# A change to a kernel

A Trainium2 kernel in raw Bass. Each change is traced through the code before it is run; then its result is given, and at the end why.

## The inputs

From the reference program:

~~~python
D_MODEL = 2048
BATCH = 1
SEQ = 256
DEPTH = 1
CHUNK = 64
D_MIX = D_MODEL
NORM_EPS = 1e-6
DSA_WIDTH = D_MIX // 2
DSA_HEAD_DIM = 128
DSA_HEADS = DSA_WIDTH // DSA_HEAD_DIM
IDX_HEADS = 16
IDX_DIM = 64
TOPK_MAX = 256
ROPE_THETA = 10000.0
RWKV_WIDTH = D_MIX - DSA_WIDTH
RWKV_HEAD_DIM = 64
RWKV_HEADS = RWKV_WIDTH // RWKV_HEAD_DIM
DECAY_LORA = 64
AICL_LORA = 64
GATE_LORA = 160
GN_EPS = 64e-5
N_GROUPS = 4
EXPERTS_PER_GROUP = 4
N_EXPERTS = N_GROUPS * EXPERTS_PER_GROUP
TOP_K_IN_GROUP = 2
D_EXPERT = 512
DSA_SPLITS = (DSA_WIDTH, DSA_WIDTH, DSA_WIDTH, IDX_HEADS * IDX_DIM, IDX_DIM, IDX_HEADS)
RWKV_SPLITS = (RWKV_WIDTH, DECAY_LORA, RWKV_WIDTH, RWKV_WIDTH, AICL_LORA, GATE_LORA)
DSA_COLS = sum(DSA_SPLITS)
RWKV_COLS = sum(RWKV_SPLITS)
IN_COLS = DSA_COLS + RWKV_COLS
MIX_WIDTH = D_MODEL // 2
N_BRANCHES = 3
EPS = 1e-6
CHUNK_2 = 128
GM_WIDTH = MIX_WIDTH
GM_GROUP_CH = 128
GM_GROUPS = GM_WIDTH // GM_GROUP_CH
S5_WIDTH = MIX_WIDTH
S5_GROUP_CH = 16
def setup_inputs(seed=0):
    out = dict(first_inputs(seed))
    for name, value in second_inputs(seed + 1).items():
        if name != "x":
            out[name + "_2"] = value
    return out
def setup_inputs(seed=0):
    import zlib
    import numpy as np
    out = dict(_drawn_inputs(seed))
    spreads = {}
    factors = {'q_gain': 6.494,
     'k_gain': 8.0,
     'k_k': 24.227,
     'ln_x_w': 16.124,
     'ln_x_b': 24.054,
     'b_route_group': 8.0,
     'b_route_expert': 29.539,
     'b_gate_2': 7.335,
     'gm_norm_g_2': 43.128,
     's5_lambda_re_2': 64.0,
     's5_lambda_im_2': 50.304,
     's5_log_dt_2': 51.856,
     's5_b_re_2': 64.0,
     's5_b_im_2': 64.0,
     's5_c_re_2': 64.0,
     's5_c_im_2': 64.0,
     's5_b_glu_2': 200.0,
     'g_ffn': 4.439,
     'gm_b_s_2': 19.545,
     's5_w_glu_2': 17.887,
     'norm1_g_2': 4.545,
     's5_d_2': 3.271,
     'norm2_g_2': 8.0}
    for name, (base, spread) in spreads.items():
        noise = np.random.default_rng([zlib.crc32(name.encode()), seed]).standard_normal(out[name].shape)
        drawn = base * np.exp(spread * noise) if base else spread * noise
        out[name] = __import__('jax').numpy.asarray(drawn.astype(out[name].dtype))
    for name, factor in factors.items():
        out[name] = (out[name] * factor).astype(out[name].dtype)
    return out
~~~

## The kernel

This version passes the check below. Parts that the changes do not touch are left out, as marked.

~~~python
from contextlib import ExitStack
import numpy as np
import concourse.bass as bass
from concourse import mybir
F32 = mybir.dt.float32
F32R = mybir.dt.float32r
ALU = mybir.AluOpType
ACT = mybir.ActivationFunctionType
AX_X = mybir.AxisListType.X
P = 128
T = 256
D = 2048
KT = D // P
MIX = D // 2
MT = MIX // P
# ... lines 16 to 24 left out
RING = 4
WORK = 27600
PIECE = 2 * UNIT
BANKS = 4
S5_TILES = 32
NEG = -1.0e30
DECAY = float(np.exp(-0.5))
MOE_UNITS = 12
TILES = 3
def expert_tiles(r):
    return TT if r == 0 else 1
HALF = P // 2
LAST = NG - 1
# ... lines 38 to 42 left out
    for before, x in zip(experts, experts[1:]):
# ... lines 44 to 58 left out
MOE_ORDER = moe_order()
# ... lines 60 to 66 left out
    taken, turned, place, before = [0] * BANKS, 0, {}, {}
# ... lines 68 to 80 left out
    for at, (r, j, w, k) in enumerate(MOE_ORDER):
# ... lines 82 to 85 left out
        if at in TURNED_AT:
            x = TURNED_AT[at]
            before[x] = turned
            tiles(*x, "T")
            turned += expert_tiles(x[0])
    for n in range(4):
        for tt in range(TT):
# ... lines 93 to 99 left out
    first, uses = {}, {}
    for name, n, taken in SECTIONS:
        first[name], uses[name] = u, use
# ... lines 103 to 105 left out
U0, B0, UNITS = offsets()
MOE_SLOTS = (4, 5, 0, 1, 2, 3)
def slot(u):
    return MOE_SLOTS[(u - U0["moe"]) % len(MOE_SLOTS)] if U0["moe"] <= u < U0["p2"] else u % RING
def loads(u):
    n = u - U0["moe"]
    if n < 0:
        return u // RING + 1
    if u < U0["p2"]:
        return n // len(MOE_SLOTS) + 1 + (U0["moe"] // RING if slot(u) < RING else 0)
    moe = U0["p2"] - U0["moe"]
    return u // RING + 1 - moe // RING + moe // len(MOE_SLOTS)
R_HOT, R_GROUP, R_EXPERT, R_ORDER, R_KEY, R_DONE = 7, 8, 13, 20, 25, 53
VEC = {}
# ... lines 120 to 171 left out
        self.sem, self.number, self.taken = sem, {step: n + 1 for n, step in enumerate(order)}, 0
# ... lines 173 to 178 left out
S5_FIRST, S5_END = 21, 21 + 3 * MT
# ... lines 180 to 225 left out
def build(nc, A, out):
    ctx = ExitStack()
    with ctx:
        def sb(name, shape):
            return ctx.enter_context(nc.sbuf_tensor(name, shape, F32))
        def sem(name):
            return ctx.enter_context(nc.semaphore(name))
        V = sb("V", [P, NV])
        RS = sb("RS", [P, T])
# ... lines 235 to 239 left out
        def split_memory(kind, suffix, pieces):
# ... lines 241 to 243 left out
            with ExitStack() as c:
                return [c.enter_context(nc.sbuf_tensor(n + suffix, shape, kind)) for n, shape in shapes]
        def split_places(kind, suffix, pieces):
# ... lines 247 to 249 left out
            with ExitStack() as c:
                return [c.enter_context(nc.sbuf_tensor(n + suffix, shape, kind)) for n, shape in shapes][6:]
        ring, HT, YT, XT, C, SQ, work = split_memory(F32, "", [WORK])
        ring_r, HT_r, YT_r, XT_r, C_r, SQ_r, *work_r = split_memory(F32R, "_r", [PIECE] * (WORK // PIECE) + [WORK % PIECE])
        _, XG = split_places(F32R, "_tokens", [2 * PIECE, TILES * PIECE])
        PG = ctx.enter_context(nc.psum_tensor("PG", [P, BANKS, 512], F32))
        PX = ctx.enter_context(nc.psum_tensor("PX", [P, 4, 512], F32))
        def con(name):
            return C[:, CON[name][0]:CON[name][1]]
        def vec(name, i=0):
            return V[:, VEC[name][0] + i:VEC[name][0] + i + 1]
        taken = [0]
        def area(n, at=None):
            if at is not None:
                taken[0] = at
            a = work[:, taken[0]:taken[0] + n]
            taken[0] += n
            assert taken[0] <= WORK, taken[0]
            return a
        def cube(a, n):
            return a.rearrange("p (a b) -> p a b", a=n)
        def rounded_floats(at, n):
            assert at % PIECE + n <= PIECE
            return work_r[at // PIECE][:, at % PIECE:at % PIECE + n]
        def rounded(at, n):
            return cube(rounded_floats(at, n * T), n)
# ... lines 276 to 282 stand in the diff
        hid_hi, hid_lo = sem("mlp_hidden_high"), sem("mlp_hidden_low")
        bank_free = [sem(f"bank_free{i}") for i in range(BANKS)]
# ... lines 285 to 292 left out
        dve_chain, act_chain = sem("dve_chain"), sem("act_chain")
# ... lines 294 to 306 left out
        g_out, g_hi = (sem("gathered_" + n) for n in ("tokens", "high"))
# ... lines 308 to 311 left out
        y_hi, y_lo = (sem("expert_out_" + n) for n in ("high", "low"))
        s_small = sem("smallest_scalar")
# ... lines 314 to 321 stand in the diff
            "outputs", "outputs_taken", "gelu"))
        pool_chain = sem("pool_chain")
# ... lines 324 to 328 left out
        c_zero, s_yb = sem("s5_zeroed"), sem("glu_out")
        DQ = cube(area(DSA_TILES * T, 0), DSA_TILES)
# ... lines 331 to 340 left out
        MBK = area(4 * T).rearrange("p (h tt a n) -> p h tt a n", h=2, tt=TT, a=2)
        MKK = area(4 * T).rearrange("p (h tt a n) -> p h tt a n", h=2, tt=TT, a=2)
# ... lines 343 to 345 left out
        ZP, ZT = area(P), area(P)
# ... lines 347 to 355 left out
        MSB = cube(area(16 * T), 16)
# ... lines 357 to 368 left out
        xt = XT[:, :, :].rearrange("p a t -> p (a t)")
# ... lines 370 to 380 left out
        H_HI, H_LO = rounded(0, KT), rounded(PIECE, KT)
# ... lines 382 to 407 left out
        S5IN = cube(area(MT * T, 0), MT)
        UV = cube(area(2 * MT * T), 2 * MT)
        QKV = cube(area(3 * MT * T), 3 * MT)
        gates_at = taken[0]
# ... lines 412 to 430 stand in the diff
        GVT = xt[:, 0:2048].rearrange("p (tt n) -> p tt n", tt=TT)
        AVT = xt[:, 2048:4096].rearrange("p (tt n) -> p tt n", tt=TT)
        SPAT = cube(area(MT * P, gates_at + 28 * T), MT)
        SPAT_B = area(MT * P)
        ZS, LN_, SP_, WW = (cube(area(2 * 384), 2) for _ in range(4))
        M_HI = rounded(gates_at, KT)
        HID = cube(area(KT * T, gates_at), KT)
        HID_LO, HID_HI = rounded(gates_at, KT), HT_r
        H2_HI, H2_LO = rounded(gates_at + 2 * KT * T, KT), rounded(gates_at + KT * T, KT)
# ... lines 440 to 452 stand in the diff
            return bank_free[use % BANKS]
        def times_taken(use):
            return use // BANKS + (MOE_TAKEN[use % BANKS] - max(MOE_TAKEN) if use >= B0["p2"] else 0)
        def wait_bank(eng, use, more=0):
            if use >= BANKS:
                eng.wait_ge(free_bank(use), times_taken(use) + more)
        def wait_taken(eng, use, more=0):
# ... lines 460 to 464 left out
        def wait_expert_bank(eng, *key):
            eng.wait_ge(expert_free(*key), B0["moe"] // BANKS + MOE_PLACE[key][1])
        def wait_expert_taken(eng, *key):
            eng.wait_ge(expert_free(*key), B0["moe"] // BANKS + MOE_PLACE[key][1] + 1)
        ADDED = [B0["wo"], None, B0["wo2"], B0["mlp"] + 72 + KT]
        def added(eng, q, n, tt):
            if q == 1:
                wait_expert_taken(eng, "scatter", n, tt)
# ... lines 473 to 479 stand in the diff
            if h % 4 == 2:
                return rounded_floats(WORK - UNIT // 2, UNIT // 2)
# ... lines 482 to 485 left out
        def half_high(act, h):
            u, c = h // 2, slice(h % 2 * (UNIT // 2), (h % 2 + 1) * (UNIT // 2))
            act.wait_ge(slot_full[u % RING], 16 * (u // RING + 1))
            if h >= 4:
                act.wait_ge(unit_done if h % 2 else half_done, u - 1)
            act.activation(high_half(h), ring[:, u % RING, c], ACT.Copy).then_inc(w_hi, 1)
        def half_low(eng, h):
            u, c = h // 2, slice(h % 2 * (UNIT // 2), (h % 2 + 1) * (UNIT // 2))
            eng.wait_ge(w_hi, h + 1)
            eng.tensor_tensor(ring_r[:, u % RING, c], ring[:, u % RING, c], high_half(h).bitcast(F32),
                              ALU.subtract).then_inc(w_lo, 1)
# ... lines 497 to 512 left out
        def split_high(act, u, more=0, first=False):
            act.wait_ge(slot_full[slot(u)], 16 * loads(u) + more * 4)
            if not first:
                act.wait_ge(unit_done, u - 1 - (U0["moe"] + 2 <= u <= U0["p2"]) + more)
            for h in range(2):
                c = slice(h * UNIT // 2, (h + 1) * UNIT // 2)
                act.activation(w_high(u)[:, c], weights(u)[:, c], ACT.Copy).then_inc(w_hi, 1)
        def split_low(dve, u, more=0):
            for h in range(2):
                c = slice(h * UNIT // 2, (h + 1) * UNIT // 2)
                dve.wait_ge(w_hi, 2 * split_count(u) + h + 1 + more * 2)
                dve.tensor_tensor(w_low(u)[:, c], weights(u)[:, c], w_high(u)[:, c].bitcast(F32),
                                  ALU.subtract).then_inc(w_lo, 1)
# ... lines 526 to 533 left out
        def tile_high(act, q, k):
            weight, high, _ = PARTS[q]
# ... lines 536 to 547 left out
        def _(sp):
# ... lines 549 to 563 left out
            for n, (r, j, w, k) in enumerate(MOE_ORDER):
# ... lines 565 to 567 left out
                at = group[r] + (U0["moe"] + j * MOE_UNITS + "GUD".index(w) * 4 + k)
                if n > 1:
                    sp.wait_ge(unit_done, u + 1 - (RING if n < len(MOE_SLOTS) else len(MOE_SLOTS)))
                sp.dma_start(weights(u), A["weights"][bass.ds(at, 1), :, :].rearrange("o p n -> p (o n)")) \
                  .then_inc(slot_full[slot(u)], 16)
# ... lines 573 to 576 left out
                    sp.dma_start(out[tt * P:tt * P + P, n * 512:n * 512 + 512],
                                 OUT[:, tt, n * 512:n * 512 + 512]).then_inc(s_out, 16)
# ... lines 579 to 594 stand in the diff
                down = tiles == 4
                for t in range(1 if down else tiles):
                    if t % 2 == 0:
                        wait_bank(pe, use + t // 2, free)
                        if down:
                            wait_bank(pe, use + 1, free)
                    for n, k in enumerate(order):
                        if t == 0 and n == 0:
                            pe.wait_ge(w_lo, s + 1 if k == 0 else s + 2)
                        elif t == 0 and n == kts // 2:
                            pe.wait_ge(w_lo, s + 2)
                        if before and t == 0:
                            before(k)
                        for t_ in (range(tiles) if down else (t,)):
                            o = PG[:, (use + t_ // 2) % BANKS, (t_ % 2) * T:(t_ % 2) * T + T]
                            c = slice((k * tiles + t_) * P, (k * tiles + t_) * P + P)
                            wh, wl = w_high(u)[:, c], w_low(u)[:, c]
                            pe.matmul(o, wh, high[:, k, :], start=(n == 0 and not (down and t_ % 2)), stop=False,
                                      skip_group_check=True)
                            pe.matmul(o, wh, low[:, k, :], start=False, stop=False, skip_group_check=True)
                            last = pe.matmul(o, wl, high[:, k, :], start=False, stop=(n == kts - 1),
                                             skip_group_check=True)
                last.then_inc(unit_done, 1)
# ... lines 618 to 975 left out
            def expert_in(n, r, j, what, part):
# ... lines 977 to 981 left out
                for kk in range(4):
# ... lines 983 to 986 left out
                    for i in range(expert_tiles(r)):
# ... lines 988 to 990 left out
                        if r == LAST:
                            both = slots(r - 1)[:, k * P:k * P + P]
                            pe.matmul(o, both, wh, start=(k == 0), stop=False, skip_group_check=True)
                            mm = pe.matmul(o[0:HALF, :], both[:, 0:HALF], wl, start=False, stop=(k == KT - 1),
                                           skip_group_check=True)
# ... lines 996 to 1020 left out
            def expert_out(n, r, j, d):
# ... lines 1022 to 1032 left out
                for k in range(4):
# ... lines 1034 to 1036 left out
                    for i in range(expert_tiles(r)):
# ... lines 1038 to 1043 left out
                        first, last = k == 0 and (r == 0 or j == 0), k == 3 and (r == 0 or j == EPG - 1)
                        if r == LAST:
                            pe.matmul(o, HE_BOTH[:, k, :], wh, start=first, stop=False, skip_group_check=True)
                            mm = pe.matmul(o[0:HALF, :], HE_BOTH[:, k, 0:HALF], wl, start=False, stop=last,
                                           skip_group_check=True)
# ... lines 1049 to 1079 left out
                    expert_turn(*TURNED_AT[n])
            for n in range(4):
                scatter(n)
# ... lines 1083 to 1137 stand in the diff
                    for k in range(MT):
                        pe.wait_ge(g_sq, k + 1)
# ... lines 1140 to 1192 left out
            for j in range(4):
                split_unit(U0["glu"] + j, B0["glu"] + j, S5_HI, XT_r[:, MT:KT, :], kts=MT, tiles=2,
                           before=fours("s5", j == 0))
            for n in range(3):
                high, low = ((YA_HI, YA_LO), (YT_r[:, MT:KT, :], YT_r[:, 0:MT, :]), (YC_HI, YC_LO))[n]
                for j in range(8):
                    split_unit(U0["br"] + 8 * n + j, B0["br"] + 8 * n + j, high, low, kts=MT, tiles=2,
                               before=fours(("ya", "yb", "yc")[n], j == 0))
            for n in range(4):
                for part in range(4):
                    tokens_unit(U0["wo2"] + 4 * n + part, B0["wo2"] + TT * n, part, M_HI, HT_r, part == 0, part == 3,
                                before=None if n else lambda k: pe.wait_ge(x_lo, SPLIT_AT["merged"] + k // 4 + 1))
# ... lines 1205 to 1210 left out
            def block_of_hidden(i, first=False):
                u, use = U0["mlp"], B0["mlp"]
                for t in range(KT):
                    split_unit(u + t, use + t, H2_HI, H2_LO, more=i * 32, free=i * 6,
                               before=whole_input if first and t == 0 else None)
                for n in range(4):
                    for part in range(4):
                        tokens_unit(u + KT + 4 * n + part, use + KT + TT * n, part, HID_HI, HID_LO, part == 0,
                                    part == 3, more=i * 32, free=i * 6,
                                    before=None if n else lambda k: pe.wait_ge(hid_lo, i * KT + (k + 1)))
# ... lines 1221 to 1224 left out
        def _(act):
            n_chain = [0]
            def link(ins):
                n_chain[0] += 1
                ins.then_inc(act_chain, 1)
                act.wait_ge(act_chain, n_chain[0])
# ... lines 1231 to 1477 left out
            def after_unit(n):
                r, j, what, part = MOE_ORDER[n]
# ... lines 1480 to 1533 left out
            act.dma_start(S5B, A["s5_b"].rearrange("p (c i n) -> p c i n", c=2, i=S5_TILES)).then_inc(c_par, 16)
            act.dma_start(S5C, A["s5_c"].rearrange("p (c i n) -> p c i n", c=2, i=S5_TILES)).then_inc(c_par, 16)
            split_high(act, U0["p2"] + 1)
            v = lambda name: V[:, VEC[name][0]:VEC[name][1]]
# ... lines 1538 to 1545 stand in the diff
                   .then_inc(free_bank(use), 1)
                if n == 3:
                    act.wait_ge(c_dve, 1)
                    act.activation(S_MAG, S_LR, ACT.Exp)
                    act.activation(S_SIN, S_R, ACT.Sin)
                    act.activation(S_COS, S_R, ACT.Sin, scale=0.5).then_inc(c_act, 1)
                if n == 8:
                    act.wait_ge(c_par, 32)
                    act.wait_ge(c_zero, 1)
                    for c in range(2):
                        for h in range(2):
# ... lines 1557 to 1574 stand in the diff
                        if k >= 4:
                            act.wait_ge(g_sum, k - 3)
                        act.activation(SQ[:, k % 4, :], UV[:, MT + k, :], ACT.Square).then_inc(g_sq, 1)
                elif g == 1:
                    act.wait_ge(g_ms, 1)
                    act.activation(RS[:, :], RS[:, :], ACT.Sqrt).then_inc(g_rt, 1)
                elif g in (3, 4):
                    for q in range(4):
                        act.wait_ge(g_t, 4 * (g - 3) + q + 1)
                        dst = (GVT, AVT)[g - 3]
                        act.activation(dst[:, q // 2, 4 * P * (q % 2):4 * P * (q % 2) + 4 * P], PX[:, q, :],
                                       ACT.Copy).then_inc(g_tt, 1)
# ... lines 1587 to 1681 left out
        def _(dve):
            n_chain = [0]
            def link(ins):
                n_chain[0] += 1
                ins.then_inc(dve_chain, 1)
                dve.wait_ge(dve_chain, n_chain[0])
# ... lines 1688 to 1837 left out
                dve.tensor_tensor(Q_, DT, bc("ident"), ALU.add)
# ... lines 1839 to 2069 left out
                    dve.scalar_tensor_tensor(gathered(k, 1), g[:, 0:TILES - 1, :], vec("g_ffn", k),
                                             gathered(k)[:, 0:TILES - 1, :].bitcast(F32), ALU.mult, ALU.subtract)
                    both = slots(LAST - 1)[:, k * P:k * P + P]
                    dve.scalar_tensor_tensor(both[:, HALF:P], g[:, TILES - 1, 0:HALF], vec("g_ffn", k),
                                             both[:, 0:HALF].bitcast(F32), ALU.mult, ALU.subtract) \
# ... lines 2075 to 2104 left out
            def after_unit(n):
                r, j, what, part = MOE_ORDER[n]
# ... lines 2107 to 2134 left out
                            dve.tensor_tensor(HE_BOTH[:, :, HALF:P], cube(expert_bank(*x, "T", i), 4)[:, :, 0:HALF],
                                              HE_BOTH[:, :, 0:HALF].bitcast(F32), ALU.subtract) \
                               .then_inc(expert_free(*x, "T", i), 1)
                            continue
                        dve.tensor_tensor(HE_LO[x[0] > 0][:, i, :], expert_bank(*x, "T", i),
                                          HE_HI[x[0] > 0][:, i, :].bitcast(F32), ALU.subtract) \
# ... lines 2141 to 2162 left out
            for tt in range(TT):
                dve.tensor_scalar(DIAG[:, tt, :], con("ident"), RT[:, 1, tt:tt + 1], None, ALU.mult).then_inc(s_diag, 1)
# ... lines 2165 to 2167 left out
            def s5_angles():
# ... lines 2169 to 2174 left out
                link(ts(S_N, S_N, -12582912.0, None, ALU.add))
                src = S_TH
                for part in (6.28125, 0.0019350051879882812, 3.019915981956753e-07):
                    link(dve.scalar_tensor_tensor(S_R, S_N, -part, src, ALU.mult, ALU.add))
# ... lines 2179 to 2185 stand in the diff
                dve.wait_ge(c_act, 2)
# ... lines 2187 to 2192 stand in the diff
                link(tt(S_B, v("lam_im"), v("lam_im"), ALU.mult))
                link(tt(S_DEN, S_A, S_B, ALU.add))
                dve.reciprocal(S_DEN, S_DEN)
                tt(S_A, S_ABR, v("lam_re"), ALU.mult)
                link(tt(S_B, S_ABI, v("lam_im"), ALU.mult))
                link(tt(S_KR, S_A, S_B, ALU.add))
                tt(S_A, S_ABI, v("lam_re"), ALU.mult)
                link(tt(S_B, S_ABR, v("lam_im"), ALU.mult))
# ... lines 2201 to 2232 stand in the diff
                tt(x1, bu(1), er, ALU.mult)
                link(tt(t1, bu(0), ei, ALU.mult))
# ... lines 2235 to 2273 stand in the diff
            two = lambda a: a.rearrange("p (o n) -> p o n", o=1).to_broadcast([P, 2, P])
            def gate_event(g):
# ... lines 2276 to 2284 left out
                if g == 2:
                    dve.wait_ge(g_in, 32)
                    dve.tensor_scalar(NEGM, con("up_strict"), -NEG, NEG, ALU.mult, ALU.add)
                    dve.tensor_tensor(SPAT, SPAT, con("up_incl").rearrange("p (o n) -> p o n", o=1)
                                      .to_broadcast([P, MT, P]), ALU.mult).then_inc(g_in, 1)
# ... lines 2290 to 2359 left out
            def block_of_hidden(i, last=False):
                for n in range(2 * KT):
# ... lines 2362 to 2373 left out
                    if n % 4 == 3 and n >= KT:
# ... lines 2375 to 2380 left out
                        if last:
                            if q == 0:
                                dve.wait_ge(s_gfin, 16)
                            for tt in range(TT):
                                added(dve, 3, q, tt)
                                c = slice(q * 512, q * 512 + 512)
                                dve.tensor_tensor(FIN[:, tt, c], residual(tt, q), GFIN[:, c], ALU.mult).then_inc(s_fin, 1)
# ... lines 2388 to 2392 left out
            dve.reciprocal(RT[:, 3, :], RT[:, 3, :]).then_inc(s_diag, 1)
            dve.wait_ge(s_diag, TT + 1)
# ... lines 2395 to 2398 left out
        def _(pool):
            pool.wait_ge(free_bank(DSA_TAKEN), DSA_TAKEN // BANKS + 1)
            for r in range(25):
                pool.wait_ge(a_sq, 1) if r < 9 else pool.wait_ge(a_nrm, r - 8)
                if r >= 4:
# ... lines 2404 to 2414 stand in the diff
                ins.then_inc(pool_chain, 1)
# ... lines 2416 to 2422 stand in the diff
            def square():
                tt(sr, ar, ar, ALU.mult)
                tt(si, ai, ai, ALU.mult)
                link(tt(tmp, ar, ai, ALU.mult))
                tt(ar, sr, si, ALU.subtract)
# ... lines 2428 to 2440 stand in the diff
                    tt(t0, re[:, :, 0:m], wide(ar, m), ALU.mult)
                    link(tt(t1, im[:, :, 0:m], wide(ai, m), ALU.mult))
                    link(tt(re[:, :, m:2 * m], t0, t1, ALU.subtract))
# ... lines 2444 to 2466 stand in the diff
                        ins.then_inc(c_tab, 1)
DSA_COLS = (MIX, MIX, MIX, IDX_HEADS * 64, 64, IDX_HEADS)
# ... lines 2469 to 2476 left out
def lay_out(x):
# ... lines 2478 to 2480 left out
    q, k, v, qi, ki, wi, r, dw, kr, vr, da, dg = (w_in[:, a:b] for a, b in zip(edges[:-1], edges[1:]))
# ... lines 2482 to 2510 left out
    V = np.zeros((P, NV), np.float32)
# ... lines 2512 to 2543 left out
~~~

## The check

Each version is built for the chip and then run in the instruction-level simulator with its race detector on. The run must end, and the outputs must be finite and agree with the reference within bounds. A version can fail by a data race, a semaphore race, a deadlock, NaN or inf, wrong values, a read of memory that it has not written, or a refusal by the build. The simulator fills memory that was never written with NaN and refuses most reads of bytes that still belong to an earlier tile.

## Change 1, to the kernel above

~~~diff
--- before.py
+++ after.py
@@ -276,7 +276,6 @@
         slot_full = [sem(f"slot_full{i}") for i in range(len(MOE_SLOTS))]
         unit_done = sem("unit_done")
         w_hi, w_lo = sem("weights_high"), sem("weights_low")
-        late_lo = sem("late_inputs_low")
         s_spill, s_back = sem("residual_stored"), sem("residual_back")
         x_hi, x_lo = sem("inputs_high"), sem("inputs_low")
         he_hi = sem("expert_hidden_high")
@@ -314,8 +313,8 @@
         s_xtok, s_lgs = sem("tokens_in"), sem("route_logits_taken")
         r_sq, r_ms, r_rt, r_turn, h_hi, h_lo = ([sem(f"residual{q}_{n}") for q in range(4)] for n in (
             "squared", "mean_square", "root", "turned", "high", "low"))
-        s_diag, s_fin, s_gfin, s_whole = (sem(n) for n in (
-            "factors_on_diagonal", "final_weighted", "final_weights_in", "p2_inputs_whole"))
+        s_diag, s_fin, s_gfin = (sem(n) for n in (
+            "factors_on_diagonal", "final_weighted", "final_weights_in"))
         s_scaled = [sem(f"final_scaled{tt}") for tt in range(TT)]
         c_act, c_dve, c_par, c_turn, c_lb, c_cd, c_tab, c_bu, c_x, c_s, c_y, c_yd, c_g = (sem("s5_" + n) for n in (
             "act", "vector", "in", "turned", "turned_taken", "out_matrix", "table", "inputs", "rotated", "states",
@@ -412,19 +411,22 @@
         GT = cube(area(3 * KT * T), 3 * KT)
         W_HI2_AT = taken[0]
         area(UNIT)
-        (S_DT, S_TH, S_LR, S_N, S_R, S_MAG, S_SIN, S_COS, S_ABR, S_ABI, S_DEN, S_KR, S_KI, S_A, S_B) = (
-            area(S5_TILES) for _ in range(15))
+        (S_DT, S_TH, S_LR, S_N, S_R, S_MAG, S_SIN, S_COS, S_ABR, S_ABI, S_DEN, S_KR, S_KI, S_A, S_B,
+         S_LAR, S_MAG2, S_KR2, S_KI2) = (area(S5_TILES) for _ in range(19))
         PW = [area(S5_TILES) for _ in range(5)]
         NEGM = area(P)
         area(0, gates_at)
         LB = area(2 * MT * P).rearrange("p (c b n) -> p c b n", c=2, b=MT)
-        CD = area(2 * S5_TILES * 32).rearrange("p (c i n) -> p c i n", c=2, i=S5_TILES)
-        ROT = area(4 * 4 * T).rearrange("p (b c n) -> p b c n", b=2, c=2)
-        XR = area(2 * 4 * T).rearrange("p (c n) -> p c n", c=2)
-        BBD = XR[:, :, :].rearrange("p c n -> p (c n)").rearrange("p (c i n) -> p c i n", c=2, i=S5_TILES)
-        TR = area(2 * 4 * T).rearrange("p (c n) -> p c n", c=2)
-        S5B = TR[:, 0, :].rearrange("p (c i n) -> p c i n", c=2, i=S5_TILES)
-        S5C = TR[:, 1, :].rearrange("p (c i n) -> p c i n", c=2, i=S5_TILES)
+        by_tile = lambda a: a.rearrange("p (c i n) -> p c i n", c=2, i=S5_TILES)
+        lab, cd, cda, rot, xr, tr = (area(n) for n in (2048, 2048, 2048, 2048, 1024, 1024))
+        LAB = lab.rearrange("p (c b n) -> p c b n", c=2, b=MT)
+        CD, CDA = by_tile(cd), by_tile(cda)
+        ROT = rot.rearrange("p (b c n) -> p b c n", b=2, c=2)
+        BBD, BBD2 = by_tile(lab), by_tile(rot)
+        S5B, S5C = by_tile(xr), by_tile(tr)
+        X_RE, X_IM = xr[:, 0:512], (xr[:, 512:1024], xt[:, 3072:3584])
+        T_RE, T_IM = (tr[:, 0:512], xt[:, 2560:3072]), tr[:, 512:1024]
+        CBT = xt[:, 3840:4096].rearrange("p (b n) -> p b n", b=MT)
         POW = xt[:, 0:2048].rearrange("p (f c i n) -> p f c i n", f=2, c=2, i=S5_TILES)
         PT2 = xt[:, 2048:4096].rearrange("p (c n) -> p c n", c=2)
         PB = PT2[:, :, :].rearrange("p c n -> p (c n)").rearrange("p (c n) -> p c n", c=4)
@@ -440,13 +442,12 @@
         GFIN, FIN = area(D, 0), cube(area(TT * D), TT)
         OUT = yt.rearrange("p (tt n) -> p tt n", tt=TT)
         S5_HI = rounded(4 * MT * T, MT)
-        P2_LO = rounded(4 * MT * T, KT)
         YA_LO, YA_HI = rounded(MT * T, MT), rounded(2 * MT * T, MT)
         YC_LO, YC_HI = rounded(3 * MT * T, MT), rounded(0, MT)
         YB = YT[:, 0:MT, :]
         SQF = SQ[:, :, :].rearrange("p a t -> p (a t)")
         DIAG = RS[:, :].rearrange("p (tt n) -> p tt n", tt=TT)
-        PARTS = [(("g_ffn", H_HI, H_LO)), ("norm1", YT_r, P2_LO), ("norm2", H2_HI, H2_LO)]
+        PARTS = [(("g_ffn", H_HI, H_LO)), ("norm1", YT_r, HT_r), ("norm2", H2_HI, H2_LO)]
         block = ctx.enter_context(nc.Block())
         spill = nc.dram_tensor("residual", (P, TT, D), F32, kind="Internal").ap()
         def free_bank(use):
@@ -473,7 +474,7 @@
             else:
                 wait_taken(eng, ADDED[q] + TT * n + tt)
         def split_count(u):
-            return u if u < U0["p2"] + S5_FIRST else u - (S5_END - S5_FIRST)
+            return u
         def high_half(h):
             if h % 4 < 2:
                 return yt_r[:, h % 4 * (UNIT // 2):(h % 4 + 1) * (UNIT // 2)]
@@ -579,16 +580,6 @@
             sp.wait_ge(s_out, 128)
         @block.tensor
         def _(pe):
-            def unit(u, use, x, kts=KT, tiles=1, full=0, free=0):
-                pe.wait_ge(slot_full[slot(u)], 16 * loads(u) + full)
-                for t in range(tiles):
-                    if t % 2 == 0:
-                        wait_bank(pe, use + t // 2, free)
-                    for k in range(kts):
-                        last = pe.matmul(PG[:, (use + t // 2) % BANKS, (t % 2) * T:(t % 2) * T + T],
-                                         ring[:, u % RING, (k * tiles + t) * P:(k * tiles + t) * P + P],
-                                         x[:, k, :], start=(k == 0), stop=(k == kts - 1))
-                last.then_inc(unit_done, 1)
             def split_unit(u, use, high, low, kts=KT, tiles=1, more=0, free=0, before=None, order=None):
                 s = 2 * split_count(u) + 2 * more
                 order = order or range(kts)
@@ -1083,55 +1074,82 @@
             pe.wait_ge(s_diag, TT)
             for n in range(4):
                 turn(1, n, scaled=True)
+            def s5_turn(n, matrix):
+                pe.wait_ge(c_dve, 2 + n)
+                if n:
+                    pe.wait_ge(c_lb, 4)
+                for q in range(4):
+                    for m in range(4):
+                        b = 4 * (q % 2) + m
+                        mm = pe.transpose(PX[:, q, m * P:m * P + P],
+                                          matrix[:, q // 2, 4 * b:4 * b + 4, :].rearrange("p i n -> p (i n)"),
+                                          con("ident"))
+                mm.then_inc(c_turn, 1)
+            def s5_direct():
+                pe.wait_ge(c_cd, 4)
+                pe.wait_ge(c_lb, 4)
+                for b in range(MT):
+                    for c in range(2):
+                        for i in range(4):
+                            mm = pe.matmul(PX[32 * i:32 * i + 32, 3, 32 * b:32 * b + 32], BBD[:, c, 4 * b + i, :],
+                                           CD[:, c, 4 * b + i, :], start=(c == 0), stop=(c == 1))
+                mm.then_inc(c_turn, 1)
+            def tokens(a, odd):
+                return a.rearrange("p (k o) -> p k o", o=2)[:, :, odd]
             def s5_inputs(b):
-                if b:
-                    pe.wait_ge(c_yd, b)
-                else:
-                    pe.wait_ge(c_lb, 4)
+                if b >= 2:
+                    pe.wait_ge(c_yd, b - 1)
+                if b == 0:
+                    pe.wait_ge(c_lb, 9)
                     wait_taken(pe, B0["p2"] + 7)
-                for i in range(4):
-                    rows = slice(32 * i, 32 * i + 32)
-                    for c in range(2):
-                        mm = pe.matmul(PX[:, i, c * T:c * T + T], LB[rows, c, b, :], S5IN[rows, b, :],
-                                       start=True, stop=True)
+                for c in range(2):
+                    for odd, matrix in ((1, LB), (0, LAB)):
+                        for i in (0, 2, 1, 3):
+                            rows = slice(32 * i, 32 * i + 32)
+                            at = i % 2 * T + c * P
+                            mm = pe.matmul(PX[:, 2 * (b % 2) + i // 2, at:at + P], matrix[rows, c, b, :],
+                                           tokens(S5IN[rows, b, :], odd), start=(odd == 1), stop=(odd == 0),
+                                           skip_group_check=True)
                 mm.then_inc(c_bu, 1)
             def s5_outputs(b):
                 if b == 0:
-                    pe.wait_ge(c_cd, 4)
+                    pe.wait_ge(c_dve, 4)
                 pe.wait_ge(c_s, b + 1)
+                bank = 2 * (b % 2)
                 for i in range(4):
-                    for c in range(2):
-                        s = (TR[:, 0, :], XR[:, 1, :])[c]
-                        mm = pe.matmul(PX[32 * i:32 * i + 32, 0, 0:T], CD[:, c, 4 * b + i, :], s[:, i * T:i * T + T],
-                                       start=(c == 0), stop=(c == 1))
+                    rows = slice(32 * i, 32 * i + 32)
+                    pe.matmul(PX[rows, bank, 0:P], CBT[rows, b, :], tokens(S5IN[rows, b, :], 0), start=True, stop=False,
+                              skip_group_check=True)
+                for c in range(2):
+                    x = (T_RE, X_IM)[c][b % 2]
+                    for i in range(4):
+                        rows = slice(32 * i, 32 * i + 32)
+                        pe.matmul(PX[rows, bank, 1:P], CDA[:, c, 4 * b + i, :], x[:, i * P:i * P + P - 1], start=False,
+                                  stop=(c == 1), skip_group_check=True)
+                for c in range(2):
+                    x = (T_RE, X_IM)[c][b % 2]
+                    for i in range(4):
+                        rows = slice(32 * i, 32 * i + 32)
+                        mm = pe.matmul(PX[rows, bank, P:2 * P], CD[:, c, 4 * b + i, :], x[:, i * P:i * P + P],
+                                       start=(c == 0), stop=(c == 1), skip_group_check=True)
                 mm.then_inc(c_y, 1)
             for n in range(48):
-                if n < S5_FIRST:
-                    split_unit(U0["p2"] + n, B0["p2"] + n, YT_r, P2_LO, before=None if n else
-                               lambda k: pe.wait_ge(h_lo[1], k + 1))
-                elif n >= S5_END:
-                    split_unit(U0["p2"] + n, B0["p2"] + n, YT_r, HT_r, before=None if n > S5_END else
-                               lambda k: pe.wait_ge(late_lo, k // 4 + 1) if k % 4 == 0 else None)
-                else:
-                    if n == S5_FIRST:
-                        pe.wait_ge(s_whole, 4)
-                    unit(U0["p2"] + n, B0["p2"] + n, HT)
-                if n == S5_FIRST - 2:
-                    pe.wait_ge(c_dve, 2)
-                    for q in range(4):
-                        for m in range(4):
-                            b = 4 * (q % 2) + m
-                            mm = pe.transpose(PX[:, q, m * P:m * P + P],
-                                              BBD[:, q // 2, 4 * b:4 * b + 4, :].rearrange("p i n -> p (i n)"),
-                                              con("ident"))
-                    mm.then_inc(c_turn, 1)
+                split_unit(U0["p2"] + n, B0["p2"] + n, YT_r, HT_r, before=None if n else
+                           lambda k: pe.wait_ge(h_lo[1], k + 1))
+                if n == 12:
+                    s5_turn(0, BBD)
+                if n == 14:
+                    s5_direct()
+                if n == 15:
+                    pe.wait_ge(c_lb, 5)
+                    s5_turn(1, BBD2)
                 if n == S5_FIRST - 1:
                     s5_inputs(0)
-                if S5_FIRST <= n < S5_END and (n - S5_FIRST) % 3 == 2:
-                    b = (n - S5_FIRST) // 3
-                    s5_outputs(b)
-                    if b + 1 < MT:
-                        s5_inputs(b + 1)
+                b, part = (n - S5_FIRST) // 3, (n - S5_FIRST) % 3
+                if S5_FIRST + 3 <= n <= S5_END and part == 0:
+                    s5_outputs(b - 1)
+                if S5_FIRST <= n < S5_END - 3 and part == 2:
+                    s5_inputs(b + 1)
             def gate_event(g):
                 if g == 1:
                     pe.wait_ge(c_yd, MT)
@@ -1538,8 +1556,7 @@
             act.activation(S_DT, v("log_dt"), ACT.Exp).then_inc(c_act, 1)
             for n in range(48):
                 u, use = U0["p2"] + n, B0["p2"] + n
-                if n + 2 < S5_FIRST or n >= S5_END:
-                    split_high(act, u + 2)
+                split_high(act, u + 2)
                 act.wait_ge(unit_done, u + 1)
                 dst = S5IN[:, n, :] if n < 8 else UV[:, n - 8, :] if n < 24 else QKV[:, n - 24, :]
                 act.activation(dst, PG[:, use % BANKS, 0:T], ACT.Gelu_apprx_tanh if 8 <= n < 24 else ACT.Copy) \
@@ -1557,18 +1574,18 @@
                             act.activation(CD[64 * h:64 * h + 64, c, :, 16 * h:16 * h + 16],
                                            S5C[64 * h:64 * h + 64, c, :, :], ACT.Copy,
                                            scale=(1.0, -1.0)[c]).then_inc(c_cd, 1)
-                if n == S5_FIRST - 2:
-                    act.wait_ge(c_turn, 1)
+                if n in (12, 15):
+                    act.wait_ge(c_turn, 1 if n == 12 else 3)
                     for q in range(4):
-                        act.activation(LB[:, q // 2, 4 * (q % 2):4 * (q % 2) + 4, :],
+                        act.activation((LB if n == 12 else LAB)[:, q // 2, 4 * (q % 2):4 * (q % 2) + 4, :],
                                        PX[:, q, :].rearrange("p (m n) -> p m n", m=4), ACT.Copy).then_inc(c_lb, 1)
-                if S5_FIRST <= n < S5_END and (n - S5_FIRST) % 3 == 2:
-                    b = (n - S5_FIRST) // 3
+                if n == 14:
+                    act.wait_ge(c_turn, 2)
+                    act.activation(CBT, PX[:, 3, 0:T].rearrange("p (b n) -> p b n", b=MT), ACT.Copy).then_inc(c_lb, 1)
+                b = (n - S5_FIRST - 5) // 3
+                if b >= 0 and (n - S5_FIRST) % 3 == 2:
                     act.wait_ge(c_yd, b + 1)
                     act.activation(S5IN[:, b, :], S5IN[:, b, :], ACT.Gelu_apprx_tanh).then_inc(c_g, 1)
-                if n == S5_END - 2:
-                    for m in (0, 1):
-                        split_high(act, U0["p2"] + S5_END + m, first=True)
             def gate_event(g):
                 if g == 0:
                     for k in range(MT):
@@ -2179,7 +2196,9 @@
                     src = S_R
                 ts(S_R, S_R, 3.1415925, -3.1415925, ALU.min, ALU.max).then_inc(c_dve, 1)
                 dve.memset(CD, 0.0)
-                dve.memset(BBD, 0.0).then_inc(c_zero, 1)
+                dve.memset(CDA, 0.0)
+                dve.memset(BBD, 0.0)
+                dve.memset(BBD2, 0.0).then_inc(c_zero, 1)
             def s5_factors():
                 v = lambda name: V[:, VEC[name][0]:VEC[name][1]]
                 tt, ts = dve.tensor_tensor, dve.tensor_scalar
@@ -2187,6 +2206,8 @@
                 link(tt(S_COS, S_COS, S_COS, ALU.mult))
                 link(ts(S_COS, S_COS, -2.0, 1.0, ALU.mult, ALU.add))
                 tt(S_ABR, S_MAG, S_COS, ALU.mult)
+                tt(S_LAR, S_MAG, S_COS, ALU.mult)
+                tt(S_MAG2, S_MAG, S_MAG, ALU.mult)
                 link(tt(S_ABI, S_MAG, S_SIN, ALU.mult))
                 ts(S_ABR, S_ABR, -1.0, None, ALU.add)
                 tt(S_A, v("lam_re"), v("lam_re"), ALU.mult)
@@ -2201,32 +2222,59 @@
                 link(tt(S_KI, S_A, S_B, ALU.subtract))
                 tt(S_KR, S_KR, S_DEN, ALU.mult)
                 link(tt(S_KI, S_KI, S_DEN, ALU.mult))
-            def s5_input_matrix():
+                tt(S_A, S_KR, S_LAR, ALU.mult)
+                link(tt(S_B, S_KI, S_ABI, ALU.mult))
+                link(tt(S_KR2, S_A, S_B, ALU.subtract))
+                tt(S_A, S_KR, S_ABI, ALU.mult)
+                link(tt(S_B, S_KI, S_LAR, ALU.mult))
+                link(tt(S_KI2, S_A, S_B, ALU.add))
+            def s5_input_matrix(kr, ki, matrix):
                 tt = dve.tensor_tensor
                 dve.wait_ge(c_par, 32)
                 dve.wait_ge(c_zero, 1)
                 wide = lambda a: a.rearrange("p (i o) -> p i o", o=1).to_broadcast([P, S5_TILES, 16])
                 a4 = lambda n: PB[:, n, :].rearrange("p (i n) -> p i n", i=S5_TILES)
                 br, bi = S5B[:, 0, :, :], S5B[:, 1, :, :]
-                tt(a4(0), br, wide(S_KR), ALU.mult)
-                tt(a4(1), bi, wide(S_KI), ALU.mult)
-                tt(a4(2), bi, wide(S_KR), ALU.mult)
-                link(tt(a4(3), br, wide(S_KI), ALU.mult))
+                tt(a4(0), br, wide(kr), ALU.mult)
+                tt(a4(1), bi, wide(ki), ALU.mult)
+                tt(a4(2), bi, wide(kr), ALU.mult)
+                link(tt(a4(3), br, wide(ki), ALU.mult))
                 for h in range(2):
                     hs, cs = slice(64 * h, 64 * h + 64), slice(16 * h, 16 * h + 16)
-                    tt(BBD[hs, 0, :, cs], a4(0)[hs], a4(1)[hs], ALU.subtract)
-                    ins = tt(BBD[hs, 1, :, cs], a4(2)[hs], a4(3)[hs], ALU.add)
+                    tt(matrix[hs, 0, :, cs], a4(0)[hs], a4(1)[hs], ALU.subtract)
+                    ins = tt(matrix[hs, 1, :, cs], a4(2)[hs], a4(3)[hs], ALU.add)
                 ins.then_inc(c_dve, 1)
+            def s5_output_matrix():
+                tt = dve.tensor_tensor
+                wide = lambda a: a.rearrange("p (i o) -> p i o", o=1).to_broadcast([P, S5_TILES, 16])
+                a4 = lambda n: PB[:, n, :].rearrange("p (i n) -> p i n", i=S5_TILES)
+                cr, ci = S5C[:, 0, :, :], S5C[:, 1, :, :]
+                tt(a4(0), cr, wide(S_LAR), ALU.mult)
+                tt(a4(1), ci, wide(S_ABI), ALU.mult)
+                tt(a4(2), cr, wide(S_ABI), ALU.mult)
+                link(tt(a4(3), ci, wide(S_LAR), ALU.mult))
+                for h in range(2):
+                    hs, cs = slice(64 * h, 64 * h + 64), slice(16 * h, 16 * h + 16)
+                    tt(CDA[hs, 0, :, cs], a4(0)[hs], a4(1)[hs], ALU.subtract)
+                    ins = dve.scalar_tensor_tensor(CDA[hs, 1, :, cs], a4(2)[hs], -1.0, a4(3)[hs], ALU.mult, ALU.subtract)
+                ins.then_inc(c_dve, 1)
+            def s5_out(b):
+                dve.wait_ge(c_y, b + 1)
+                x = S5IN[:, b, :].rearrange("p (k o) -> p o k", o=2)
+                y = PX[:, 2 * (b % 2), 0:T].rearrange("p (o k) -> p o k", o=2)
+                dve.scalar_tensor_tensor(x, x, vec("s5_d", b), y, ALU.mult, ALU.add).then_inc(c_yd, 1)
             def s5_scan(b):
                 tt = dve.tensor_tensor
+                first = U0["p2"] + S5_FIRST + 3 * b
                 w = lambda a: a.rearrange("p (i t) -> p i t", i=4)
-                bu = lambda c: PX[:, :, c * T:c * T + T]
+                bu = lambda c: PX[:, 2 * (b % 2):2 * (b % 2) + 2, :].rearrange("p a n -> p (a n)") \
+                    .rearrange("p (i c k) -> p i c k", i=4, c=2)[:, :, c, :]
                 er, ei = w(ROT[:, b % 2, 0, :]), w(ROT[:, b % 2, 1, :])
-                x0, x1, t0, t1 = w(XR[:, 0, :]), w(XR[:, 1, :]), w(TR[:, 0, :]), w(TR[:, 1, :])
+                x0, x1, t0, t1 = w(X_RE), w(X_IM[b % 2]), w(T_RE[b % 2]), w(T_IM)
+                split_low(dve, first + 1)
                 dve.wait_ge(c_bu, b + 1)
                 dve.wait_ge(c_tab, b + 1)
                 if b == 0:
-                    dve.wait_ge(c_lb, 4)
                     dve.wait_ge(c_cd, 4)
                 tt(x0, bu(0), er, ALU.mult)
                 tt(t0, bu(1), ei, ALU.mult)
@@ -2235,39 +2283,41 @@
                 tt(x0, x0, t0, ALU.add)
                 tt(x1, x1, t1, ALU.subtract).then_inc(c_x, 1)
                 dve.wait_ge(c_x, b + 1)
-                for i in range(4):
-                    mag = S_MAG[:, 4 * b + i:4 * b + i + 1].to_broadcast([P, T])
-                    for x in (x0, x1):
-                        ins = dve.tensor_tensor_scan(x[:, i, :], mag, x[:, i, :], 0.0, ALU.mult, ALU.add)
-                link(ins)
+                def scans(tiles):
+                    for i in tiles:
+                        mag = S_MAG2[:, 4 * b + i:4 * b + i + 1].to_broadcast([P, P])
+                        for x in (x0, x1):
+                            ins = dve.tensor_tensor_scan(x[:, i, :], mag, x[:, i, :], 0.0, ALU.mult, ALU.add)
+                    return ins
+                scans((0, 1))
+                split_low(dve, first + 2)
+                if b:
+                    s5_out(b - 1)
+                link(scans((2, 3)))
                 tt(t0, x0, er, ALU.mult)
                 link(tt(t1, x1, ei, ALU.mult))
-                link(tt(t0, t0, t1, ALU.subtract))
-                tt(t1, x0, ei, ALU.mult)
+                split_low(dve, first + 3)
+                tt(t0, t0, t1, ALU.subtract)
                 link(tt(x1, x1, er, ALU.mult))
+                link(tt(t1, x0, ei, ALU.mult))
                 tt(x1, x1, t1, ALU.add).then_inc(c_s, 1)
-                if b == MT - 1:
-                    for m in (0, 1):
-                        split_low(dve, U0["p2"] + S5_END + m)
-                dve.wait_ge(c_y, b + 1)
-                dve.scalar_tensor_tensor(S5IN[:, b, :], S5IN[:, b, :], vec("s5_d", b), PX[:, 0, 0:T], ALU.mult,
-                                         ALU.add).then_inc(c_yd, 1)
             dve.wait_ge(s_spill, 64)
-            for n in range(S5_FIRST - 2):
+            for n in range(S5_FIRST - 1):
                 split_low(dve, U0["p2"] + n + 2)
                 if n == 1:
                     s5_angles()
                 if n == 5:
                     s5_factors()
-                if n == 9:
-                    s5_input_matrix()
+                if n == 6:
+                    s5_input_matrix(S_KR, S_KI, BBD)
+                if n == 7:
+                    s5_input_matrix(S_KR2, S_KI2, BBD2)
+                if n == 8:
+                    s5_output_matrix()
             for b in range(MT):
                 s5_scan(b)
-            dve.wait_ge(unit_done, U0["p2"] + S5_END)
-            for q in range(4):
-                c = slice(4 * q, 4 * q + 4)
-                dve.tensor_tensor(HT_r[:, c, :], HT[:, c, :], YT_r[:, c, :].bitcast(F32),
-                                  ALU.subtract).then_inc(late_lo, 1)
+            split_low(dve, U0["p2"] + S5_END + 1)
+            s5_out(MT - 1)
             for n in range(S5_END, 48):
                 split_low(dve, U0["p2"] + n + 2)
             diag = lambda a: a.rearrange("p (b n) -> p b n", b=3)[:, 0:3:2, :]
@@ -2404,11 +2454,6 @@
                     pool.wait_ge(a_rope, r - 3)
                 pool.tensor_tensor(ROPE_C[:, r % 4, :], DQ[:, r, :], con("cos64" if r < 9 else "cos128"),
                                    ALU.mult).then_inc(a_cos, 1)
-            for q in range(4):
-                c = slice(4 * q, 4 * q + 4)
-                pool.wait_ge(h_lo[1], 4 * q + 4)
-                pool.tensor_tensor(HT[:, c, :], YT_r[:, c, :].bitcast(F32), P2_LO[:, c, :].bitcast(F32),
-                                   ALU.add).then_inc(s_whole, 1)
             n_chain = [0]
             def link(ins):
                 n_chain[0] += 1
@@ -2416,7 +2461,7 @@
                 pool.wait_ge(pool_chain, n_chain[0])
             tt = pool.tensor_tensor
             pool.wait_ge(s_spill, 64)
-            pool.wait_ge(c_dve, 2)
+            pool.wait_ge(c_dve, 4)
             ar, ai, sr, si, tmp = PW
             p2 = [POW[:, f, c, :, :] for f in range(2) for c in range(2)]
             wide = lambda a, n: a.rearrange("p (i o) -> p i o", o=1).to_broadcast([P, S5_TILES, n])
@@ -2428,13 +2473,14 @@
                 link(tt(ai, tmp, tmp, ALU.add))
             link(pool.tensor_copy(ar, S_COS))
             link(pool.tensor_copy(ai, S_SIN))
+            square()
             for f in range(2):
                 re, im = POW[:, f, 0, :, :], POW[:, f, 1, :, :]
                 pool.memset(re[:, :, 0:1], 1.0)
                 link(pool.memset(im[:, :, 0:1], 0.0))
                 pool.tensor_copy(re[:, :, 1:2], ar.rearrange("p (i o) -> p i o", o=1))
                 link(pool.tensor_copy(im[:, :, 1:2], ai.rearrange("p (i o) -> p i o", o=1)))
-                for m in (2, 4, 8):
+                for m in (2, 4) if f else (2, 4, 8):
                     square()
                     t0 = PT2[:, 0, 0:S5_TILES * m].rearrange("p (i n) -> p i n", i=S5_TILES)
                     t1 = PT2[:, 1, 0:S5_TILES * m].rearrange("p (i n) -> p i n", i=S5_TILES)
@@ -2444,23 +2490,25 @@
                     tt(t0, re[:, :, 0:m], wide(ai, m), ALU.mult)
                     link(tt(t1, im[:, :, 0:m], wide(ar, m), ALU.mult))
                     link(tt(im[:, :, m:2 * m], t0, t1, ALU.add))
-                square()
+                if f == 0:
+                    square()
+            pool.wait_ge(c_turn, 3)
             for b in range(MT):
                 if b:
                     pool.wait_ge(c_tab, b)
                 for c in range(2):
                     for i in range(4):
                         i_ = 4 * b + i
-                        J = lambda k: POW[:, 0, k, i_, :].rearrange("p (o n) -> p o n", o=1).to_broadcast([P, 16, 16])
-                        F = lambda k: POW[:, 1, k, i_, :].rearrange("p (n o) -> p n o", o=1).to_broadcast([P, 16, 16])
-                        o = lambda a: a[:, i * T:i * T + T].rearrange("p (c j) -> p c j", c=16)
+                        J = lambda k: POW[:, 0, k, i_, :].rearrange("p (o n) -> p o n", o=1).to_broadcast([P, 8, 16])
+                        F = lambda k: POW[:, 1, k, i_, 0:8].rearrange("p (n o) -> p n o", o=1).to_broadcast([P, 8, 16])
+                        o = lambda a: a[:, i * P:i * P + P].rearrange("p (c j) -> p c j", c=8)
                         if b >= 2 and c == 0 and i == 0:
                             pool.wait_ge(c_s, b - 1)
                         tt(o(ROT[:, b % 2, c, :]), J(0), F(c), ALU.mult)
                         ins = tt(o(PT2[:, 0, :]), J(1), F(1 - c), ALU.mult)
                     link(ins)
                     r = ROT[:, b % 2, c, :]
-                    ins = tt(r, r, PT2[:, 0, :], ALU.subtract if c == 0 else ALU.add)
+                    ins = tt(r, r, PT2[:, 0, 0:512], ALU.subtract if c == 0 else ALU.add)
                     if c == 0:
                         link(ins)
                     else:
~~~

### Trace

1. The hunks in order:
 - Semaphores `late_lo` and `s_whole` go.
 - `S_LAR, S_MAG2, S_KR2, S_KI2` are added. The S5 buffers are laid out anew (`lab, cd, cda, rot, xr, tr`, and `CBT`, `X_IM[1]`, `T_RE[1]` in `xt`).
 - `P2_LO` goes, and `PARTS` norm1 low becomes `HT_r`. `split_count` becomes `u`, and the PE `unit` goes.
 - PE: `s5_turn`, `s5_direct`, and new `s5_inputs` and `s5_outputs` with even and odd tokens over two PX banks per b.
 - ACT: every unit is split; LB, CBT and LAB are copied at n=12, 14, 15; the gelu comes later.
 - DVE: new factors, matrices, `s5_out` and scans of 128 steps.
 - Pool: the sum into HT goes, the start waits for `c_dve` 4, and the rotation has 128 steps.

2. Space. `gates_at` is (8+16+24)·256 = 12288. The S5 block is LB 2048 + 4·2048 + 2·1024 = 12288, which fills exactly GT's span to 24576. Above it: UNIT (16·128 = 2048) gives 26624, 19·32 gives 27232, PW 160 gives 27392, NEGM 128 gives 27520. WORK is 27600 floats, so 80 floats (320 bytes) remain. It fits.

3. Aliases. BBD lies in `lab`, the bytes of LAB. Readers of BBD are `s5_turn(0)` and `s5_direct`. ACT writes LAB at n=15 after `act.wait_ge(c_turn, ... 3)`, and `c_turn` 3 comes from `s5_turn(1)`, later on the PE queue. BBD2 lies in `rot`; Pool writes ROT only after `pool.wait_ge(c_turn, 3)`. S5B and S5C lie in `xr` and `tr`; DVE itself reads them for the matrices, and ACT's read of S5C is closed by `dve.wait_ge(c_cd, 4)`.

4. PB and Pool's temporaries share `xt[2048:4096]`. Pool starts at `c_dve` 4, after `s5_output_matrix`. Pool's tables use PT2 columns 0:256 in each half, and its rotation uses 0:512 of half 0. CBT at 3840:4096 and `T_RE[1]` at 2560:3072 lie outside. `X_IM[1]` at 3072:3584 meets the table temporary, but scan 1 waits for `c_tab` 2, which comes after the tables. PB's own fourth part covers CBT; ACT writes CBT after unit 14, whose low weights DVE makes after n=8's matrix. Ordered.

5. Turn counts. n=12: `c_turn` 1, ACT adds 4 to `c_lb`. n=14: `s5_direct` waits for `c_lb` 4, `c_turn` 2, CBT copy makes `c_lb` 5. n=15: PE waits for 5 and for `c_dve` 3, `c_turn` 3, four copies make 9. `s5_inputs(0)` waits for 9. PX is free and both matrices exist.

6. Splits. The DVE pre-loop runs 20 trips, units 2 to 21. Scan 0 adds 22, 23, 24; a middle scan (b=3, first=30) adds 31 to 33; scan 7 adds 43 to 45. Then comes 46, then 47 to 49 from n=45..47. None is missing or doubled, which agrees with `split_count(u) = u`.

7. Could the queues lock? Unit 24 needs the low of 24, issued in scan 0 before `c_s`. PE's `s5_inputs(1)` follows unit 23, and `s5_outputs(0)` follows unit 24. Scan 1 splits 25 and 26 before `s5_out(0)` waits for `c_y` 1; ACT's high of 26 needs unit 25, which PE reaches once `c_s` 1 is given. ACT waits for `c_yd` 1 at n=26, after issuing the split of 28. Last: `s5_outputs(7)` follows unit 45, whose low scan 7 made; ACT waits for `c_yd` 8 at n=47. No cycle.

8. Bank reuse. `s5_inputs(2)` reuses banks 0 and 1 after `c_yd` 1, so after `s5_out(0)`. `s5_outputs(b)` overwrites bank `2 * (b % 2)` after `c_s` b+1, when `bu` has been read. `T_RE` and `X_IM` alternate, and scan b+2 is behind `c_y` b+1. `bu` unfolds to i·256 + c·128 over two banks, matching `at` and `i // 2`.

9. Do the written bits survive in `s5_inputs`? For b=0, c=0 the order on PE is:
 - odd=1: i=0 goes to bank 0, columns 0:128, start=True; i=2 to bank 1, 0:128, start; i=1 to bank 0, 256:384, start; i=3 to bank 1, 256:384, start.
 - odd=0: the same four outputs in that order, with start=False.
 Each output has 128 partitions (`matrix[rows, c, b, :]` has 128 columns), so it covers all four quadrants; `rows` only selects the contraction rows. The Trainium skill's PSUM page states that a `first_mm` matmul clears the bits of the whole 2 KiB bank over the quadrants it writes, and that a later matmul without it overwrites where the bit is clear. The start for i=1 therefore clears the bits of columns 0:128 that i=0 set. When i=0 comes back with LAB, its bits are clear, so LAB·u_even replaces LB·u_odd. Bank 1 does the same to i=2. Only i=1 and i=3 add up.

10. Does anything restore the bits between? Between the two halves stand only these matmuls. `skip_group_check=True` removes a check, not the clearing. For c=1 the pattern repeats at columns 128:256, losing i=0 and i=2 again; c=0's data stay but are already wrong. In `split_unit`, `start=(n == 0 and not (down and t_ % 2))` gives one start per bank for interleaved groups, which the new loop does not do. The fault recurs for every b.

11. `s5_outputs` for comparison: output i occupies quadrant i alone. CBT starts columns 0:128, CDA adds on 1:128, and only afterwards does CD start 128:256. Nothing accumulates in 0:128 after that clear, so this is sound. `s5_direct` closes each pair before the next start in the same quadrant, also sound.

12. A second question on `s5_inputs`: row tiles 0 and 1 now write the same bank and quadrants, where the old code gave each i its own bank. The PSUM page warns that different row tiles writing one bank at once collide. The order 0, 2, 1, 3 separates them by one matmul but no wait orders them. Whether the race detector models overlap inside the PE queue is not shown, so this is possible, not certain.

13. `HT_r` as the low input: the removed Pool sum was the writer that conflicted with it, and no HT rebuild remains. PE waits for `h_lo[1]` k+1. HT's earlier readers stand in left-out lines.

14. Weighing. The lost LB·u_odd term is certain on every schedule. It removes the odd token's term of every pair for half of the state tiles. The row-tile overlap is only possible. The forecast is a run that ends with finite, wrong outputs.

Verdict before the run: it gives wrong values (chance of passing: 7 in 100).

### Result

The version failed with a data race.

~~~text
RaceCondition: Single-core race (core 0)
WRITE(XT) without proper synchronization with prior op READ(XT) which is DVE instruction #1568, but this WRITE is only synchronized with DVE instructions through #1567.
Prior Instruction I-27666 : DVE TensorTensor wait:S[dve_chain]>=219 out=[dt.float32@work0_set+14336:[[27600, 64], [32, 32], [1, 16]]] in=[dt.float32@XT_set+2048:[[4096, 64], [1, 512]], dt.float32@XT_set+2560:[[4096, 64], [1, 512]]] op=AluOpType.subtract 
Current Instruction I-27676 : DVE TensorTensor wait:S[s5_zeroed]>=1 out=[dt.float32@XT_set+2048:[[4096, 128], [1, 512]]] in=[dt.float32@work0_set+22528:[[27600, 128], [1, 512]], dt.float32@work0_set+27168:[[27600, 128], [1, 32], [0, 16]]] op=AluOpType.mult 
~~~

## Trying a fix

The prior read is the `h == 0` subtract of `s5_input_matrix(S_KR, S_KI, BBD)`: it reads PB at XT 2048 and 2560 and writes BBD at 12288 + 2048 = 14336. The current write is the first multiply of the call for `BBD2`, whose scalar is `S_KR2` (26624 + 17·32 = 27168). Only `a4(3)` is linked; the closing reads signal `c_dve`, which DVE never awaits. The two added calls set this off. Each must wait for the preceding `c_dve` count, 2 or 3. The same slip: scan b overwrites the shared `T_IM` before the last add of scan b-1 is awaited, since `s5_out` moved later; `c_s` b supplies that order. Separately, step 9's repeated starts in `s5_inputs` would still lose terms, so each bank gets one start per `c`.

~~~diff
--- before.py
+++ after.py
@@ -1109,5 +1109,5 @@
                             at = i % 2 * T + c * P
                             mm = pe.matmul(PX[:, 2 * (b % 2) + i // 2, at:at + P], matrix[rows, c, b, :],
-                                           tokens(S5IN[rows, b, :], odd), start=(odd == 1), stop=(odd == 0),
+                                           tokens(S5IN[rows, b, :], odd), start=(odd == 1 and i % 2 == 0), stop=(odd == 0),
                                            skip_group_check=True)
                 mm.then_inc(c_bu, 1)
@@ -2273,4 +2273,6 @@
                 x0, x1, t0, t1 = w(X_RE), w(X_IM[b % 2]), w(T_RE[b % 2]), w(T_IM)
                 split_low(dve, first + 1)
+                if b:
+                    dve.wait_ge(c_s, b)
                 dve.wait_ge(c_bu, b + 1)
                 dve.wait_ge(c_tab, b + 1)
@@ -2312,6 +2314,8 @@
                     s5_input_matrix(S_KR, S_KI, BBD)
                 if n == 7:
+                    dve.wait_ge(c_dve, 2)
                     s5_input_matrix(S_KR2, S_KI2, BBD2)
                 if n == 8:
+                    dve.wait_ge(c_dve, 3)
                     s5_output_matrix()
             for b in range(MT):
~~~

The counts 2, 3 and b come from DVE instructions already issued, so the waits cannot lock. They close the PB and `T_IM` reuse. With starts only at i=0 and i=2, i=1 and i=3 overwrite on cleared bits and all four outputs then accumulate. No space changes. What remains is left-out code: who last reads HT before it takes the low inputs, and when the `SPAT` load enters bytes now held by `CDA`. A pass is likelier than not. Chance of passing: 73 in 100.

The patched version failed with a data race.

~~~text
PsumBankConflict: PSUM bank conflict (core 0): PE WRITE(PX) and the earlier PE WRITE(PX) both use PSUM bank 4, partitions 0-31, and nothing orders them: the earlier instruction is PE instruction #8551 and engine PE is only synchronized with PE instructions through #8454. PSUM collision: two Tensor Engine matmuls from different row tiles (stationary operands at SBUF partitions 0 and 32, tiling mode 32x128) write the same PSUM bank quadrant (partitions 0-127 and 0-127) without ordering. The PE array runs different row tiles of one tiling mode concurrently; on trn2 this is NRT error 1004 (PSUM_COLLISION) at 4 or more fp32 columns per matmul and silently wrong sums at 1-2 columns. Order the two with a semaphore wait, or put them on different banks. (neuron-cc's scheduler fences such pairs, in a pass concourse does not run; Tile serializes the accesses to each PSUM bank.)
[cut]
~~~

### A second try, on top of the first

The two reported races are gone; another fault that they hid now shows. Step 12 held it possible. Both named accesses are PE writes to bank 4, which is PX bank 0 after the four PG banks. In `s5_inputs`, i=0 and i=1 read rows from 0 and 32 and share bank `i // 2` = 0; the change packed them there, where each i had its own bank. The order 0, 2, 1, 3 is no wait. The pair 2 and 3 has the same fault in PX bank 1. A repair must finish one row tile per bank before the next starts while keeping two banks per b. So 0 and 2 complete both `c` first, signal `c_bu`, PE waits 2b+1, then 1 and 3 follow; DVE waits 2b+2. Every pair is closed before its bank's next start, so `odd == 1` can start again.

~~~diff
--- before.py
+++ after.py
@@ -1103,13 +1103,16 @@
                     pe.wait_ge(c_lb, 9)
                     wait_taken(pe, B0["p2"] + 7)
-                for c in range(2):
-                    for odd, matrix in ((1, LB), (0, LAB)):
-                        for i in (0, 2, 1, 3):
-                            rows = slice(32 * i, 32 * i + 32)
-                            at = i % 2 * T + c * P
-                            mm = pe.matmul(PX[:, 2 * (b % 2) + i // 2, at:at + P], matrix[rows, c, b, :],
-                                           tokens(S5IN[rows, b, :], odd), start=(odd == 1 and i % 2 == 0), stop=(odd == 0),
-                                           skip_group_check=True)
-                mm.then_inc(c_bu, 1)
+                for half in range(2):
+                    if half:
+                        pe.wait_ge(c_bu, 2 * b + 1)
+                    for c in range(2):
+                        for odd, matrix in ((1, LB), (0, LAB)):
+                            for i in (half, half + 2):
+                                rows = slice(32 * i, 32 * i + 32)
+                                at = half * T + c * P
+                                mm = pe.matmul(PX[:, 2 * (b % 2) + i // 2, at:at + P], matrix[rows, c, b, :],
+                                               tokens(S5IN[rows, b, :], odd), start=(odd == 1), stop=(odd == 0),
+                                               skip_group_check=True)
+                    mm.then_inc(c_bu, 1)
             def s5_outputs(b):
                 if b == 0:
@@ -2275,5 +2278,5 @@
                 if b:
                     dve.wait_ge(c_s, b)
-                dve.wait_ge(c_bu, b + 1)
+                dve.wait_ge(c_bu, 2 * b + 2)
                 dve.wait_ge(c_tab, b + 1)
                 if b == 0:
~~~

PE awaits only a matmul that it has already issued, so no lock arises, and `c_bu` reaches 2b+2 when all sixteen matmuls of b are done. Row tiles sharing a bank are then ordered, and no start interrupts an open pair. In `s5_outputs` the `CBT` row tiles write separate quadrants. The remaining risk is a further fault behind this one: the `CBT` to `CDA` hand-over in one quadrant, or left-out users of HT and `SPAT`. Chance of passing: 75 in 100.

The patched version passed the check.

The pass confirms the patched version as a whole, in the simulator; it was not run on a chip. No run tested the `c_s` wait or the start order alone. The waits for `c_dve` 2 and 3 order the PB reuse that the first message names; by the model below they only satisfy the check. The wait for `c_bu` cures the row-tile collision, and the price is that row tiles 0 and 2 must finish before 1 and 3 start. The second try's "The two reported races are gone" is wrong: only one had been reported, the PB race, and `T_IM` never was. Its mention of left-out HT and `SPAT` users was a guess.

## Why change 1 failed

The first message's rule is that a DVE write after a DVE read of the same bytes needs a wait or an explicit drain between them, even in one queue. Before the change PB was filled once, and its next writer, Pool, waited for `c_dve`. `T_IM` was protected by `dve.wait_ge(c_y, b + 1)` at the end of each scan.

On a chip the extra wait appears needless. By the VectorE page's model, the first h=1 instruction starts in another quadrant and is held until every earlier Vector instruction has finished; the first subtraction of `split_low`, starting back in quadrant 0, is held in turn. So this pair harms only the checker (not run).

The second run's rule is stated by its message and by the Trainium skill's PSUM page: two matmuls from different row tiles of one tiling mode may not write one bank and quadrant at once, and program order on PE is not enough. The old kernel gave each i its own bank, `PX[:, i, c * T:c * T + T]`.

The trace in hindsight. Step 4 went wrong. It tested "PB and Pool's temporaries share `xt[2048:4096]`" and ordered Pool and ACT against DVE, but never DVE against itself: three calls now write `a4(0)` where the old kernel had one. Listing each call's last reads and the waits before the next call's first write shows it.

Step 8 has the same gap. "`T_RE` and `X_IM` alternate" leaves out `T_IM`, which does not. The last add of a scan reads it and the next scan rewrites it. Without `dve.wait_ge(c_s, b)` this is likely a later race; no run reached it unrepaired.

Step 7 has a slip of one that leaves its conclusion standing: `split_high` waits for `unit_done` at u - 1, and unit u is finished at u + 1, so the high part of 26 needs unit 24, not unit 25, and does not depend on `c_s` 1.

Step 12 named the fault of the second run, but step 14 ranked it as only possible. The PSUM page's rule on row tiles already called for a wait, which one matmul in between does not supply.

The fault of steps 9 and 10 stands by the PSUM page: the start for i=1 clears i=0's bits in the shared bank. It was ranked first, although both races come before any comparison of values. The patched version lacks it, since i=0 and i=2 finish both `c` before i=1 and i=3 start. No run showed the wrong values themselves.

To carry over. When a change calls a helper again over the same scratch, or removes a wait between loop trips, check that some wait on that engine, direct or through another engine's signal, or an explicit drain covers the last readers before the first rewrite; this checker demands one even in one DVE queue. When it lets different row tiles of one tiling mode write one PSUM bank and quadrant, check for a wait or an explicit drain between them. When several sums share a bank and quadrant, check for starts that clear an open sum.
